# A change to a kernel

A Trainium2 kernel in raw Bass. Each change is traced through the code before it is run; then its result is given, and at the end why.

## The inputs

From the reference program:

~~~python
D_MODEL = 1024
BATCH = 1
SEQ = 1024
DEPTH = 1
GLA_HEADS = 4
GLA_KEY_DIM = D_MODEL // 2
GLA_VALUE_DIM = D_MODEL
GLA_HEAD_K = GLA_KEY_DIM // GLA_HEADS
GLA_HEAD_V = GLA_VALUE_DIM // GLA_HEADS
GATE_RANK = 16
GATE_NORMALIZER = 16.0
CHUNK = 64
POOL_GROUPS = 4
POOL_WIDTH = D_MODEL // 2
POOL_GROUP_W = POOL_WIDTH // POOL_GROUPS
POOL_OUT_GROUP_W = D_MODEL // POOL_GROUPS
POOL_WINDOWS = (2, 4, 8, 16)
N_BRANCHES = 2
D_FF = -(-8 * D_MODEL // (3 * 256)) * 256
IN_WIDTH = 2 * GLA_KEY_DIM + 2 * GLA_VALUE_DIM + 2 * GATE_RANK + POOL_WIDTH + N_BRANCHES * D_MODEL
EPS = 1e-6
ML_HEADS = 4
ML_QK = 64
ML_V = 128
ML_CONV = 4
ML_CHUNK = 64
MLA_HEADS = 8
MLA_NOPE = 64
MLA_ROPE = 32
MLA_V = 64
MLA_Q_RANK = 256
MLA_KV_RANK = 128
ROPE_THETA = 10000.0
Q_BLOCK = 128
D_FF_2 = 4 * D_MODEL
ML_WIDTH = ML_HEADS * ML_V
MLA_WIDTH = MLA_HEADS * MLA_V
MIX_WIDTH = ML_WIDTH + MLA_WIDTH
QK_COLS = 2 * ML_HEADS * ML_QK
GATE_COLS = 2 * ML_HEADS
_drawn_inputs = setup_inputs
def setup_inputs(seed=0):
    out = dict(first_inputs(seed))
    for name, value in second_inputs(seed + 1).items():
        if name != "x":
            out[name + "_2"] = value
    return out
def setup_inputs(seed=0):
    import zlib
    import numpy as np
    out = dict(_drawn_inputs(seed))
    spreads = {}
    factors = {'b_decay_fwd': 3.6,
     'b_decay_bwd': 3.493,
     'conv_b_2': 23.009,
     'q_norm_2': 6.955,
     'kv_norm_2': 4.3,
     'ml_head_norm_2': 8.0}
    for name, (base, spread) in spreads.items():
        noise = np.random.default_rng([zlib.crc32(name.encode()), seed]).standard_normal(out[name].shape)
        drawn = base * np.exp(spread * noise) if base else spread * noise
        out[name] = jnp.asarray(drawn.astype(out[name].dtype))
    for name, factor in factors.items():
        out[name] = (out[name] * factor).astype(out[name].dtype)
    return out
~~~

## The kernel

This version passes the check below. Parts that the changes do not touch are left out, as marked.

~~~python
from contextlib import ExitStack
import concourse.bass as bass
from concourse import mybir
ALU = mybir.AluOpType
ACT = mybir.ActivationFunctionType
AX = mybir.AxisListType
F32 = mybir.dt.float32
F32R = mybir.dt.float32r
I32 = mybir.dt.int32
BF16 = mybir.dt.bfloat16
P = 128
D = 1024
T = 1024
KT = D // P
HALF = 512
EPS = 1e-6
GH = 4
C = T // P
# ... lines 19 to 38 left out
U_QKV = U_IN2 + N_IN2
U_WO2 = U_QKV + 16
# ... lines 41 to 79 left out
LAST = {1: P1O - 1, 2: P1O + 3, 3: P1O + 7, 4: P2O - 1, 5: P2O + 3, 6: P2O + 7, 7: P2O + 11}
# ... lines 81 to 87 left out
    for first, versions, order in ((0, (1, 2, 3), (0, 3, 4, 1, 2, 5, 6)), (P2, (4, 5, 6, 7), ORDER)):
# ... lines 89 to 102 left out
def par(u):
    return u % 2
def nth(u):
    return u // 2 + 1
class Step:
    def __init__(self, c, s=0, i=0):
        self.c, self.s, self.i = c, s, i
    def __add__(self, k):
        return Step(self.c + k, self.s, self.i)
    def times(self, m, plus=0):
        v = self.c * m + plus
        return self.i * (self.s * m) + v if self.s else v
    @property
    def par(self):
        return self.c % 2
    def nth(self, plus=0):
        v = self.c // 2 + 1 + plus
        return self.i * (self.s // 2) + v if self.s else v
    def landed(self):
        return self.i * (8 * self.s) + LANDED[self.c] if self.s else LANDED[self.c]
# ... lines 123 to 151 left out
def two_block_kernel(nc, A, out):
# ... lines 153 to 178 left out
    with ctx:
        def sb(name, shape, dt=F32, c=ctx):
            return c.enter_context(nc.sbuf_tensor(name, shape, dt))
        S = {n: ctx.enter_context(nc.semaphore(n)) for n in SEMS}
# ... lines 183 to 199 left out
        S["r_bc_loaded"] = [ctx.enter_context(nc.semaphore(f"r_bc_loaded{i}")) for i in range(4)]
        PS = [ctx.enter_context(nc.psum_tensor(f"ps{i}", [P, T], F32)) for i in range(4)]
# ... lines 202 to 205 left out
        stage = sb("stage", [P, 2, T])
        ssq = sb("ssq", [P, T])
        rstd = sb("rstd", [P, T])
        ident = sb("ident", [P, P])
# ... lines 210 to 224 left out
        with ExitStack() as s:
# ... lines 226 to 230 left out
            ks = sb("ks", [P, T], F32, s)
# ... lines 232 to 236 left out
            wup = sb("wup", [32, 2, HALF], F32, s)
# ... lines 238 to 244 left out
        m2hi = sb("m2hi", [P, KT, T], F32R, s_m2)
        m2lo = sb("m2lo", [P, KT, T], F32R, s_m2)
        with ExitStack() as s:
            m1hi = sb("m1hi", [P, KT, T], F32R, s)
            m1lo = sb("m1lo", [P, KT, T], F32R, s)
            wpool = sb("wpool", [P, 4, 256], F32, s)
        with ExitStack() as s:
            kT = sb("kT", [P, 8, T], F32, s)
# ... lines 253 to 263 stand in the diff
            lat = sb("lat", [P, 3, T], F32, s)
            lat_r = sb("lat_r", [P, 2, T], F32, s)
            lat_s = sb("lat_s", [P, 3, T], F32, s)
            cb = sb("cb", [P, 4, T + 4], F32, s)
# ... lines 268 to 274 left out
        ophi = [at(f"op_hi{r}", [P, 4, HALF], R0 + 16 * r, F32R) for r in range(8)]
        oplo = [at(f"op_lo{r}", [P, 4, HALF], R0 + 16 * r + 8, F32R) for r in range(8)]
        fresh = [at(f"op_raw{r}", [P, 4, HALF], R0 + 16 * r + 8) for r in range(8)]
        ophi3 = [at(f"op3_hi{r}", [P, 3, HALF], R0 + 16 * r, F32R) for r in range(8)]
        oplo3 = [at(f"op3_lo{r}", [P, 3, HALF], R0 + 16 * r + 6, F32R) for r in range(8)]
        fresh3 = [at(f"op3_raw{r}", [P, 3, HALF], R0 + 16 * r + 6) for r in range(8)]
        tcomb = [at("t_comb0", [P, 4, HALF], R0 + 112), at("t_comb1", [P, 4, HALF], 40)]
# ... lines 282 to 288 left out
        first_, u2a, u2b, u3_ = [at(f"s_{n}", [P, HALF], kb) for n, kb in
                                 (("p0", R0 + 128), ("u2", R0 + 130), ("u2_of_1", R0 + 118), ("u3", 70))]
        tring = [at(f"t_ring{i}", [P, HALF], 68 + 2 * i) for i in range(2)]
        xt = [at(f"x_turned{i}", [P, T], R0 + 104 + 4 * i) for i in range(2)]
        hb0 = [at("hidden_blocks0", [P, 5, HALF], 4), at("hidden_blocks1", [P, 2, HALF], 16)]
        hb1 = [at("hidden_blocks2", [P, 6, HALF], 20), at("hidden_blocks3", [P, 1, HALF], 14)]
# ... lines 295 to 312 left out
        def load_unit(sp, u, src, nk=KT, parts=None):
            if u.c >= 2:
                sp.wait_ge(S["w_split"], u.times(1, -1))
            dst = raw[:, u.par, 0:nk * P].rearrange("p (k c) -> p k c", k=nk)
            for (a, b, s_) in parts or [(0, P, src)]:
                sp.dma_start(dst[:, :, a:b], s_).then_inc(S["w_landed"][u.par], 16)
        def split_unit(pool, u, nk=KT):
            n = nk * P
            r, h, lo = raw[:, u.par, 0:n], whi[:, u.par, 0:n], wlo[:, u.par, 0:n]
            pool.wait_ge(S["w_landed"][u.par], u.landed())
            if u.c >= 2:
                pool.wait_ge(S["unit_done"], u.times(1, -1))
# ... lines 325 to 331 stand in the diff
            elif u.c >= 2:
                pe.wait_ge(S["unit_out"][u.par], u.nth(-1))
            out = PS[u.par if pair is None else pair] if to is None else to
            ks = ks or tuple(range(nk))
            hi, lo = w or (whi[:, u.par, :], wlo[:, u.par, :])
            for k in ks:
                if wait_k:
                    wait_k(k)
                w_h, w_l = hi[:, k * P:(k + 1) * P], lo[:, k * P:(k + 1) * P]
                for n, (w, x) in enumerate(((w_h, xhi), (w_h, xlo), (w_l, xhi))):
# ... lines 342 to 349 stand in the diff
                act.wait_ge(S["sq_added"], m - 1)
            act.activation(stage[:, m % 2, :], src, ACT.Square).then_inc(S["sq_done"], 1)
        def norm_add(dve, name, k, src=None):
            m = SQ_BASE[name] + k
            sq = stage[:, m % 2, :] if src is None else src
# ... lines 355 to 363 left out
        def sum_tokens(pe, pair, tiles):
            for c in range(C):
                for k, src in enumerate(tiles):
                    mm = pe.matmul(PS[pair][:, c * P:(c + 1) * P], src[:, c * P:(c + 1) * P], ones[:, :],
                                   start=(k == 0), stop=(k == len(tiles) - 1))
            return mm
        def spread_tokens(pe, pair, diagonal):
            for b in range(2):
                mm = pe.matmul(PS[pair][:, b * HALF:(b + 1) * HALF], ones[:, :],
                               diagonal[:, b * HALF:(b + 1) * HALF], start=True, stop=True)
            return mm
        def diagonal(dve, out, i):
            return dve.tensor_tensor(by_tile(out), ident[:, :].rearrange("p (o t) -> p o t", o=1)
                                     .to_broadcast([P, C, P]), tok(i).to_broadcast([P, C, P]), ALU.mult)
        def norm_sum(pe, name, nk, ps=2):
            pe.wait_ge(S["sq_added"], SQ_BASE[name] + nk)
            sum_tokens(pe, ps, [ssq]).then_inc(S["norm_sum"], 1)
        def norm_spread(pe, name, ps=2):
            pe.wait_ge(S["norm_mean"], 3 * (NORM_AT[name] + 1))
            spread_tokens(pe, ps, ssq).then_inc(S["norm_sum"], 1)
        def norm_mean(dve, name, nk, ps=2):
            n = NORM_AT[name] + 1
            dve.wait_ge(S["norm_sum"], 2 * n - 1)
            dve.tensor_scalar(tok(0), by_tile(PS[ps][:, :])[:, :, 0:1], 1.0 / (nk * P), EPS, ALU.mult, ALU.add)\
# ... lines 388 to 397 left out
        def scale_hi(act, k, src, g, hi):
            act.activation(hi[:, k, :], src, ACT.Copy, scale=g).then_inc(S["hi_ready"], 1)
        def scale_lo(dve, at, k, src, g, hi, lo):
            dve.wait_ge(S["hi_ready"], at + k + 1)
            dve.scalar_tensor_tensor(out=lo[:, k, :], in0=src, scalar=g, in1=hi[:, k, :].bitcast(F32),
                                     op0=ALU.mult, op1=ALU.subtract).then_inc(S["lo_ready"], 1)
        OPERAND = {"mix": 0, "mix2": 8}
        def norm_act(act, name, ready, g=None, hi=None, src=acc, nk=KT, dst=rstd):
            for k in range(nk):
                ready(act, k)
                if hi is not None:
                    scale_hi(act, k, src[:, k, :], col(g, k), hi)
                norm_square(act, name, k, src[:, k, :])
            norm_root(act, name, dst[:, :])
        def norm_dve(dve, name, ready, g=None, hi=None, lo=None, src=acc, nk=KT):
            for k in range(nk):
# ... lines 414 to 424 left out
        def store_dve(dve, u, first, before, pair=None):
            dve.wait_ge(S["unit_done"], u.times(1, 1))
# ... lines 427 to 429 left out
            dve.tensor_tensor(stage[:, u.par, :], PS[u.par if pair is None else pair][:, :], rstd[:, :],
                              ALU.mult).then_inc(S["unit_out"][u.par], 1)
        def store_act(act, u, dst):
            act.wait_ge(S["unit_out"][u.par], u.nth())
            act.dma_start(dst, stage[:, u.par, :]).then_inc(S["stored"][u.par], 16)
# ... lines 435 to 442 left out
        def start_pool(pool):
            pool.memset(ident[:, :], 0.0).then_inc(S["consts_ready"], 1)
# ... lines 445 to 449 left out
            pool.affine_select(out=ident[:, :], in_=ident[:, :], compare_op=ALU.not_equal, fill=1.0, base=0,
                               pattern=[[-1, P]], channel_multiplier=1).then_inc(S["consts_ready"], 1)
            pool.affine_select(out=maskb[:, :], in_=maskb[:, :], compare_op=ALU.is_gt, fill=0.0, base=0,
                               pattern=[[-1, P]], channel_multiplier=1).then_inc(S["consts_ready"], 1)
            pool.affine_select(out=negm16[:, :], in_=negm16[:, :], compare_op=ALU.is_ge, fill=-BIG, base=0,
                               pattern=[[-1, P]], channel_multiplier=1).then_inc(S["consts_ready"], 1)
            pool.affine_select(out=ident16[:, :], in_=ident16[:, :], compare_op=ALU.not_equal, fill=1.0, base=0,
                               pattern=[[-1, P]], channel_multiplier=1).then_inc(S["consts_ready"], 1)
# ... lines 458 to 470 left out
        def start_pe(pe):
            pe.wait_ge(S["consts_ready"], N_CONST)
            for h in range(2):
# ... lines 474 to 477 left out
                for k in range(KT):
# ... lines 479 to 481 left out
                    bank = PS[n % 4 // 2][:, n % 2 * HALF:n % 2 * HALF + HALF]
                    for c in range(4):
                        tr = pe.transpose(bank[:, c * P:(c + 1) * P],
# ... lines 485 to 515 left out
        def in_pe(pe):
            def do(e, u, c0, j, r0=None):
                first = j == 0
# ... lines 519 to 591 left out
        def gla_pe(pe):
            pe.wait_ge(S["gla_loaded"], 48)
            pe.wait_ge(S["unit_out"][1], MID0 // 2)
            def z(h, d):
# ... lines 596 to 599 left out
                for b in range(2):
                    mm = pe.matmul(PS[3 - 2 * d][:, b * HALF:(b + 1) * HALF], wup[:, d, h * P:(h + 1) * P],
                                   lrT[:, b * HALF:(b + 1) * HALF], start=True, stop=True)
                mm.then_inc(S["z_ready"], 1)
            def turn_v(h):
                pe.wait_ge(S["v_loaded"], 16 * (h + 1))
                if h:
                    pe.wait_ge(S["o_gate"], 4 * h - 1)
                for half in range(2):
                    if half:
                        pe.wait_ge(S["z_min"], 2 * h + 1)
                        pe.wait_ge(S["z_log"], 6 * h + 1)
                    for c in range(4):
                        for e in range(2):
                            tr = pe.transpose(PS[2 + half][:, c * 256 + e * P:c * 256 + (e + 1) * P],
                                              gv[:, e, (4 * half + c) * P:(4 * half + c + 1) * P], ident[:, :])
                    tr.then_inc(S["vt_ready"], 1)
            def scores(h, d):
                n = 2 * h + d
                pe.wait_ge(S["qk_weighted"], 4 * n + 3)
                if d == 0 and h:
                    pe.wait_ge(S["o_gate"], 4 * h - 3)
                if d == 1:
                    pe.wait_ge(S["z_min"], n + 1)
                    pe.wait_ge(S["z_log"], 3 * n + 1)
                for c in range(C):
                    mm = pe.matmul(PS[1][:, c * P:(c + 1) * P], ks[:, c * P:(c + 1) * P],
                                   qs[:, c * P:(c + 1) * P], start=True, stop=True)
                mm.then_inc(S["sc_ready"], 1)
            def turn_k(h, d):
# ... lines 630 to 634 left out
                for c in range(C):
                    tr = pe.transpose(PS[2][:, c * P:(c + 1) * P], kd[:, c * P:(c + 1) * P], ident[:, :])
                tr.then_inc(S["kdt_ready"], 1)
            def keys_values(h, d):
                pe.wait_ge(S["kdtok_ready"], 2 * h + d + 1)
                for i, c in enumerate(order(d)[:C - 1]):
                    mm = pe.matmul(PS[3 - i // 4][:, i % 4 * 256:(i % 4 + 1) * 256], kdtok[:, c, :],
# ... lines 642 to 645 left out
            def output(h):
# ... lines 647 to 649 left out
                for e in range(2):
                    for c in range(C):
# ... lines 652 to 657 left out
                        for i, (w, x) in enumerate(terms):
                            mm = pe.matmul(o, w, x, start=(i == 0), stop=(i == len(terms) - 1))
                    mm.then_inc(S["o_ready"], 1)
            def square_sum(h):
                pe.wait_ge(S["o_norm"], 4 * h + 1)
                sum_tokens(pe, 3, [mn]).then_inc(S["o_sum"], 1)
# ... lines 664 to 694 left out
        def gla_act(act):
# ... lines 696 to 700 left out
            for h in range(GH):
                for d in range(2):
                    n = 2 * h + d
                    bias = col("b_decay_bwd" if d else "b_decay_fwd", h)
# ... lines 705 to 968 left out
                dve.tensor_tensor(a, PS[u.par][:, :], a, ALU.mult).then_inc(S["unit_out"][u.par], 1)
# ... lines 970 to 1472 left out
        def in2_pe(pe):
            pe.wait_ge(*count("s_post", posted(P1_LAST - 1, "12")))
            for j in range(N_IN2):
# ... lines 1476 to 1483 left out
                if j == 8:
                    pe.wait_ge(S["g_step"], 3 * C - 1)
                    pe.wait_ge(S["rstd_ready"], NORM_AT["mix2"] + 1)
                    for w, row in enumerate((arow, mrow)):
                        for i in range(C):
                            tr = pe.transpose(PS[2][:, 32 * w + 4 * i:32 * w + 4 * i + 4],
# ... lines 1490 to 1568 left out
        acol = small[:, 0:32]
        cq = acc[:, 3:7, :]
        RP = slice(64, 128)
        NOPE, RO, SW = slice(0, 64), slice(64, 96), slice(96, 128)
        CS, CSQ, KR, KROPE = acc[RP, 0, :], acc[RP, 1, :], acc[RP, 2, :], acc[RO, 7, :]
# ... lines 1574 to 1577 left out
        def angles(dve, part):
            if part == 0:
                dve.wait_ge(S["mla_loaded"], 32)
                dve.tensor_copy(CS, CSQ.bitcast(I32)).then_inc(S["ang_step"], 1)
                dve.wait_ge(S["ang_step"], 1)
                dve.tensor_scalar(CS, CS, ptab[RP, 0:1], None, ALU.mult).then_inc(S["ang_step"], 1)
# ... lines 1584 to 1587 left out
                dve.tensor_scalar(CSQ, CSQ, MAGIC, None, ALU.add).then_inc(S["ang_step"], 1)
                dve.wait_ge(S["ang_step"], 4)
                dve.tensor_scalar(CSQ, CSQ, MAGIC, None, ALU.subtract).then_inc(S["ang_step"], 1)
                return
            for i, part in enumerate(TWO_PI):
                dve.wait_ge(S["ang_step"], 3 + i + 2)
                dve.scalar_tensor_tensor(out=CS, in0=CSQ, scalar=-part, in1=CS,
                                         op0=ALU.mult, op1=ALU.add).then_inc(S["ang_step"], 1)
            dve.wait_ge(S["ang_step"], 8)
            dve.tensor_scalar(CSQ, CS, ptab[RP, 1:2], PI, ALU.add, ALU.min).then_inc(S["ang_step"], 1)
            dve.wait_ge(S["ang_step"], 9)
            dve.tensor_scalar(CSQ, CSQ, -PI, None, ALU.max).then_inc(S["ang_step"], 1)
# ... lines 1600 to 1608 left out
        def rope_key(dve):
            dve.wait_ge(S["rope_sin"], 1)
            dve.tensor_scalar(CS, CS, ptab[RP, 2:3], None, ALU.mult).then_inc(S["ang_step"], 1)
            dve.wait_ge(S["ang_step"], 11)
            dve.wait_ge(S["lat_loaded"], 32)
            dve.tensor_tensor(KROPE, acc[RO, 2, :], acc[RO, 0, :], ALU.mult).then_inc(S["ang_step"], 1)
            dve.tensor_tensor(acc[RO, 1, :], acc[SW, 2, :], acc[SW, 0, :], ALU.mult).then_inc(S["ang_step"], 1)
            dve.wait_ge(S["ang_step"], 13)
            dve.tensor_tensor(KROPE, KROPE, acc[RO, 1, :], ALU.add).then_inc(S["ang_step"], 1)
        def gates_sp(sp):
            sp.wait_ge(S["x_spilled"], 32)
            sp.wait_ge(S["stored"][U_IN2 % 2], stored2(0))
            sp.dma_start(CSQ.bitcast(I32), A["positions_2"].to_broadcast([64, T])).then_inc(S["mla_loaded"], 16)
# ... lines 1622 to 1628 left out
        def rows_sp(sp, first):
            for J in (first, first + 1):
# ... lines 1631 to 1633 left out
        def gates_act(act):
            act.wait_ge(S["gates_loaded"], 64)
            bf = small[0:4, 61:62]
            act.activation(lf, fz, ACT.Abs, bias=bf).then_inc(S["f_log"], 1)
            act.wait_ge(S["f_log"], 1)
            act.activation(lf, lf, ACT.Exp, scale=-1.0).then_inc(S["f_log"], 1)
            act.wait_ge(S["f_log"], 2)
            act.activation(lf, lf, ACT.Ln, bias=1.0).then_inc(S["f_log"], 1)
        def gates_dve(dve):
# ... lines 1643 to 1650 left out
            dve.tensor_tensor(lf, fz, lf, ALU.subtract).then_inc(S["m_step"], 1)
# ... lines 1652 to 1654 left out
        def rows_dve(dve, J):
            dve.wait_ge(S["m_step"], 5)
            s = slice(J * P, T)
            b = slice(J * P, (J + 1) * P)
# ... lines 1659 to 1663 left out
            dve.tensor_tensor(arow[:, b], ig[:, b], grow[:, b], ALU.subtract).then_inc(S["g_step"], 1)
            if J >= 2:
                dve.wait_ge(S["r_stored"][J % 2], 16 * (J // 2))
            dve.tensor_tensor(rrow[J % 2][:, s], grow[:, s], mrow[:, s], ALU.subtract)\
# ... lines 1668 to 1681 left out
        ROT, VTH = x4[:, 0, :], x4[:, 3, :]
# ... lines 1683 to 1685 left out
        def mla_sp(sp):
            for h in range(8):
                q0 = h * 96
                load_unit(sp, Step(U_QKV + 2 * h), None, 2, parts=[
# ... lines 1690 to 1695 stand in the diff
                split_unit(pool, Step(U_QKV + 2 * h + 1), 1)
        def vt_act(act, h):
            act.wait_ge(S["vh_t"], h + 1)
            act.activation(Vt[:, :, h, :], PS[3][:, 0:HALF].rearrange("p (c e) -> p c e", c=C), ACT.Copy)\
# ... lines 1700 to 1706 stand in the diff
                if h == 3:
                    act.wait_ge(S["mq_stored"], 64)
                act.wait_ge(S["unit_done"], uq.times(1, 1))
                act.activation(qT[NOPE, h, :], PS[uq.par][NOPE, :], ACT.Copy).then_inc(S["q_copied"], 1)
                act.wait_ge(S["unit_done"], uk.times(1, 1))
                act.activation(kT[NOPE, h, :], PS[uk.par][NOPE, :], ACT.Copy)
# ... lines 1713 to 1719 stand in the diff
            for n, (h, i) in enumerate(NQ):
                N = (i + 1) * P
                act.wait_ge(S["s_stat"], 2 * n + 2)
                if n >= 2:
                    act.wait_ge(S["pt_ready"], n - 1)
                act.activation(x4[:, n % 2, 0:N], PS[n % 2][:, 0:N], ACT.Exp, bias=sm(n, 1), scale=QK_SCALE,
# ... lines 1726 to 1735 stand in the diff
        def pt_copy(act, n):
            N = (NQ[n][1] + 1) * P
            act.wait_ge(S["pt_ready"], n + 1)
# ... lines 1739 to 1747 stand in the diff
            dve.tensor_copy(ROT[RP, :], CS).then_inc(S["cs_moved"], 1)
            dve.wait_ge(S["cs_moved"], 1)
            for h in range(8):
                uq = Step(U_QKV + 2 * h)
                q = PS[uq.par]
                dve.wait_ge(S["q_copied"], h + 1)
# ... lines 1754 to 1760 stand in the diff
                dve.wait_ge(S["q_a"], h + 1)
                dve.tensor_tensor(qT[RO, h, :], qT[RO, h, :], x4[RO, 1, :], ALU.add).then_inc(S["q_rope"], 1)
            def normalise(n):
                N = (NQ[n][1] + 1) * P
                dve.wait_ge(S["p_ready"], n + 1)
                dve.reciprocal(sm(n, 3), sm(n, 2)).then_inc(S["rs_inv"], 1)
# ... lines 1767 to 1776 stand in the diff
                dve.tensor_reduce(sm(n, 0), PS[n % 2][:, 0:N], AX.X, ALU.max).then_inc(S["s_stat"], 1)
                dve.wait_ge(S["s_stat"], 2 * n + 1)
# ... lines 1779 to 1788 stand in the diff
                pe.wait_ge(S["unit_out"][uk.par], uk.nth())
                if h:
                    pe.wait_ge(S["vh_tok"], h)
                else:
                    pe.wait_ge(S["lat_rstd"], 2)
                for c in range(C):
                    tr = pe.transpose(PS[3][:, c * 64:(c + 1) * 64], VTH[RP, c * P:(c + 1) * P],
                                      ident[RP, RP])
                tr.then_inc(S["vh_t"], 1)
            pe.wait_ge(S["latent_lo"], 3)
            for h in range(8):
                mm_unit(pe, Step(U_QKV + 2 * h), m2hi, m2lo, 2)
                if h:
# ... lines 1802 to 1813 stand in the diff
                    w = min(HALF, N - b)
                    pe.matmul(PS[n % 2][:, b:b + w], qT[0:96, h, i * P:(i + 1) * P],
                              kT[0:96, h, b:b + w], start=True, stop=True)
                mm = pe.matmul(PS[n % 2][:, N - P:N], ident16[:, :], negm16[:, :], start=False, stop=True,
                               skip_group_check=True)
                mm.then_inc(S["s_ready"], 1)
            def turn(n):
                pe.wait_ge(S["p_norm"], n + 1)
                if n:
                    pe.wait_ge(S["pt_out"], n)
                for j in range(NQ[n][1] + 1):
                    tr = pe.transpose(PS[2][:, j * P:(j + 1) * P], x4[:, n % 2, j * P:(j + 1) * P], ident[:, :])
# ... lines 1826 to 1833 stand in the diff
                    mm = pe.matmul(o, Vt[:, j, h, :], x4[:, 2 + n % 2, j * P:(j + 1) * P], start=(j == 0), stop=(j == i))
                mm.then_inc(S["pv_ready"], 1)
            scores(0)
            scores(1)
            for n in range(64):
# ... lines 1839 to 1844 stand in the diff
        NS = 4 * C
        hn, sqb, vTm = acc[:, 0, :], acc[:, 2, :], acc[:, 3, :]
# ... lines 1847 to 1852 stand in the diff
        def mlstm_sp(sp):
# ... lines 1854 to 1860 stand in the diff
                if n >= 4:
                    sp.wait_ge(S["st_w"], n - 3)
# ... lines 1863 to 1883 stand in the diff
            act.activation(omT[h % 2], omT[h % 2], ACT.Sigmoid).then_inc(S["om_sig"], 1)
        def num_act(act, h):
            act.wait_ge(S["ho_ready"], C * (h + 1))
            act.activation(sqb, PS[2][:, :], ACT.Square).then_inc(S["h_sq"], 1)
            act.activation(hn, PS[2][:, :], ACT.Copy).then_inc(S["num_copied"], 1)
        def root_act(act, h):
            act.wait_ge(S["h_step"], HS * h + 7)
            act.activation(tok(2), tok(2), ACT.Sqrt).then_inc(S["h_rstd"], 1)
# ... lines 1892 to 1904 stand in the diff
                    gate_act(act, h)
                if h and J == 2:
                    root_act(act, h - 1)
                if h and J == 5:
                    high_act(act, h - 1)
                if J == 7 and h < 3:
                    vtok_act(act, h + 1)
# ... lines 1912 to 1924 stand in the diff
                    pool.tensor_tensor(wsum[:, :], Wt[:, n % 3, :], ones[:, 0:1].to_broadcast([P, T]), ALU.mult)\
                        .then_inc(S["w_summed"], 1)
                else:
# ... lines 1928 to 1933 stand in the diff
                if step > 1:
                    dve.wait_ge(S["h_step"], HS * h + step - 1)
                if step == 1:
# ... lines 1937 to 1945 left out
                if step == 5:
                    dve.wait_ge(S["hsq_sum"], 2 * h + 1)
# ... lines 1948 to 1956 left out
                if step == 9:
                    ins = diagonal(dve, sqb, 0)
                if step == 10:
                    dve.wait_ge(S["num_copied"], h + 1)
                    dve.wait_ge(S["hsq_sum"], 2 * h + 2)
                    ins = dve.tensor_tensor(hn, PS[3][:, :], hn, ALU.mult)
                if step == 11:
                    dve.wait_ge(S["om_sig"], h + 1)
                    ins = dve.scalar_tensor_tensor(out=hn, in0=hn, scalar=col("ml_head_norm_2", h),
                                                   in1=omT[h % 2], op0=ALU.mult, op1=ALU.mult)
                ins.then_inc(S["h_step"], 1)
        def low_dve(dve, h):
            dve.wait_ge(S["mixm_hi"], h + 1)
            dve.tensor_tensor(m2lo[:, h, :], hn, m2hi[:, h, :].bitcast(F32), ALU.subtract)\
               .then_inc(S["mixm_lo"], 1)
        def mlstm_dve(dve):
            for n in range(NS):
                h, J = n // C, n % C
# ... lines 1975 to 1986 stand in the diff
                    outputs(dve, h - 1, 5, 7)
                if h and J == 2:
                    outputs(dve, h - 1, 8, 9)
                if h and J == 4:
                    outputs(dve, h - 1, 10, 11)
                if h and J == 6:
# ... lines 1993 to 2019 stand in the diff
                if J == 0:
                    pe.wait_ge(S["mv_tok"], h + 1)
                    if h:
                        pe.wait_ge(S["num_copied"], h)
                for a, b in ((J * P, HALF), (max(J * P, HALF), T)):
                    if a < b:
                        mm = pe.matmul(PS[2][:, a:b], vtok2[:, h % 2, J, :], Wt[:, n % 3, a:b],
                                       start=(J == 0), stop=(J == b // P - 1), skip_group_check=True)
                mm.then_inc(S["ho_ready"], 1)
            def denominator(h):
                pe.wait_ge(S["w_summed"], C * (h + 1))
                pe.wait_ge(S["mv_tok"], min(h + 2, 4))
# ... lines 2032 to 2063 stand in the diff
                load_unit(sp, Step(U_WO2 + j), w_out2[:, :, j * P:(j + 1) * P])
# ... lines 2065 to 2073 stand in the diff
        def wo2_act(act):
            for j in range(KT):
                u = Step(U_WO2 + j)
                act.wait_ge(S["unit_done"], u.times(1, 1))
                norm_square(act, "post_mix", j, PS[u.par][:, :])
                act.activation(acc[:, j, :], PS[u.par][:, :], ACT.Copy, scale=col("norm_post_mix_2", j))\
                   .then_inc(S["unit_out"][u.par], 1)
# ... lines 2081 to 2110 left out
        def bank(p, r):
            b = BANK[r]
            return PS[2 * (p % 2) + b // 2][:, b % 2 * HALF:(b % 2 + 1) * HALF]
# ... lines 2114 to 2136 left out
        def weight_sums(pool, p, which):
# ... lines 2138 to 2147 left out
            elif which == 2:
# ... lines 2149 to 2151 left out
                if p == 0:
                    pool.wait_ge(S["unit_done"], U_WO + KT)
                pool.tensor_tensor(s2, s1, a11, ALU.subtract).then_inc(S["sw_sum"], 1)
                pool.tensor_tensor(s3, a21, a11, ALU.subtract).then_inc(S["sw_sum"], 1)
            else:
                pool.wait_ge(*count("sw_lo", done(p, 1)))
                pool.tensor_tensor(s2, a12, s2, ALU.subtract).then_inc(S["sw_sum"], 1)
        def weight_hi(act, m):
# ... lines 2160 to 2166 left out
            if m in (0, 2):
                act.wait_ge(S["unit_done"], U_WO + KT - (1, None, 0)[m])
# ... lines 2169 to 2172 left out
            if M2 <= m < M2 + 2:
                act.wait_ge(S["unit_done"], U_END)
# ... lines 2175 to 2204 left out
        def product(pe, m):
# ... lines 2206 to 2218 left out
            for k in range(n):
                wh, wl = wshi[ring(m)][:, k * P:(k + 1) * P], wslo[ring(m)][:, k * P:(k + 1) * P]
                for i, (w, x) in enumerate(((wh, hi), (wh, lo), (wl, hi))):
                    mm = pe.matmul(out, w, x[:, k, :], start=(k == 0 and i == 0 and r < 4), stop=(k == n - 1 and i == 2),
# ... lines 2223 to 2254 left out
        def operand_load(sp, w, r):
            c = w - 1 if w < 4 else w - 4
            first = LAST[w] + 1
# ... lines 2258 to 2273 left out
        def operand_hi(act, w, r):
            first = LAST[w] + 1
            act.wait_ge(*count("op_landed", r, 16 * w))
            act.activation(hi_of(first, r)[:, :, :], fresh_of(first, r)[:, :, :], ACT.Copy).then_inc(S["op_hi"], 1)
        def operand_lo(dve, w, r):
            first = LAST[w] + 1
# ... lines 2280 to 2326 left out
        MLP = SQ_BASE["mlp"]
# ... lines 2328 to 2378 left out
        def x3_dve(dve):
# ... lines 2380 to 2384 left out
            def block_lo(n):
                r, k = (0, 4)[n // 4], n % 4
                src = acc[:, n, H1]
# ... lines 2388 to 2410 left out
            def sum_lo(n):
                r, k = (1, 2, 3, 5)[n // 4], n % 4
                src = (tcomb[1][:, k, :], tring[k % 2][:, :], tcomb[0][:, k, :], tring[k % 2][:, :])[n // 4]
# ... lines 2414 to 2452 left out
        def x3_pe(pe):
            for k in range(KT):
                pe.wait_ge(S["sq_done"], MLP + k + 1)
                for c in range(C):
                    mm = pe.matmul(PS[2][:, c * P:(c + 1) * P], stage[:, (MLP + k) % 2, c * P:(c + 1) * P],
# ... lines 2458 to 2468 left out
        def x3_turn(pe, k, also=None):
# ... lines 2470 to 2672 left out
        TURNS = [n for pair in OUT2[:3] for n in pair] + [OUT2[3][1], OUT2[3][0]]
# ... lines 2674 to 2874 left out
~~~

## The check

Each version is built for the chip and then run in the instruction-level simulator with its race detector on. The run must end, and the outputs must be finite and agree with the reference within bounds. A version can fail by a data race, a semaphore race, a deadlock, NaN or inf, wrong values, a read of memory that it has not written, or a refusal by the build. The simulator fills memory that was never written with NaN and refuses most reads of bytes that still belong to an earlier tile.

## Change 1, to the kernel above

~~~diff
--- before.py
+++ after.py
@@ -253,11 +253,11 @@
             Vt = sb("Vt", [P, C, 8, 64], F32, s)
             x4 = sb("x4", [P, 4, T], F32, s)
         with ExitStack() as s:
+            ering = sb("ering", [P, 4, T], F32, s)
+            vtok2 = sb("vtok2", [P, 2, C, P], F32, s)
+            Wt = sb("Wt", [P, 3, T], F32, s)
             qk = sb("qk", [P, 2, T], F32, s)
-            ering = sb("ering", [P, 4, T], F32, s)
-            Wt = sb("Wt", [P, 3, T], F32, s)
             wsum = sb("wsum", [P, T], F32, s)
-            vtok2 = sb("vtok2", [P, 2, C, P], F32, s)
         s_m2.close()
         with ExitStack() as s:
             lat_place = sb("lat_place", [P, 3, T], F32, s)
@@ -325,7 +325,7 @@
             pool.tensor_tensor(h, r, ones[:, 0:1].to_broadcast([P, n]), ALU.mult).then_inc(S["w_hi"], 1)
             pool.wait_ge(S["w_hi"], u.times(1, 1))
             pool.tensor_tensor(lo, r, h.bitcast(F32), ALU.subtract).then_inc(S["w_split"], 1)
-        def mm_unit(pe, u, xhi, xlo, nk=KT, wait_k=None, pair=None, to=None, ks=None, w=None):
+        def mm_unit(pe, u, xhi, xlo, nk=KT, wait_k=None, pair=None, to=None, ks=None, w=None, begin=True, end=True):
             pe.wait_ge(S["w_split"], u.times(1, 1))
             if pair is not None:
                 pe.wait_ge(S["unit_out"][(u.c - 1) % 2], nth(u.c - 1))
@@ -342,8 +342,10 @@
                     for b in range(2):
                         mm = pe.matmul(out[:, b * HALF:(b + 1) * HALF], w,
                                        x[:, k, b * HALF:(b + 1) * HALF],
-                                       start=(k == ks[0] and n == 0), stop=(k == ks[-1] and n == 2))
-            mm.then_inc(S["unit_done"], 1)
+                                       start=(begin and k == ks[0] and n == 0),
+                                       stop=(end and k == ks[-1] and n == 2))
+            if end:
+                mm.then_inc(S["unit_done"], 1)
         def norm_square(act, name, k, src):
             m = SQ_BASE[name] + k
             if m >= 2:
@@ -1690,6 +1692,11 @@
                     (0, 96, w_uq[:, :, q0:q0 + 96]), (96, 112, w_uq[:, :, q0 + 80:q0 + 96]),
                     (112, 128, w_uq[:, :, q0 + 64:q0 + 80])])
                 load_unit(sp, Step(U_QKV + 2 * h + 1), w_ukv[:, :, h * P:(h + 1) * P], 1)
+                if h == 0:
+                    sp.wait_ge(S["unit_done"], U_QKV)
+                    sp.wait_ge(S["ang_step"], 14)
+                    sp.dma_start(kT[RO, :, :], KROPE.rearrange("p (o t) -> p o t", o=1).to_broadcast([32, 8, T]))\
+                      .then_inc(S["kr_copied"], 16)
         def mla_pool(pool):
             for h in range(8):
                 split_unit(pool, Step(U_QKV + 2 * h), 2)
@@ -1700,7 +1707,6 @@
                .then_inc(S["vh_tok"], 1)
         def mla_act(act):
             act.wait_ge(S["unit_done"], U_QKV)
-            act.wait_ge(S["ang_step"], 14)
             act.wait_ge(S["cs_moved"], 1)
             for h in range(8):
                 uq, uk = Step(U_QKV + 2 * h), Step(U_QKV + 2 * h + 1)
@@ -1713,7 +1719,6 @@
                 if h:
                     act.wait_ge(S["vh_t"], h)
                 act.activation(VTH[RP, :], PS[uk.par][RP, :], ACT.Copy).then_inc(S["unit_out"][uk.par], 1)
-                act.activation(kT[RO, h, :], KROPE, ACT.Copy).then_inc(S["kr_copied"], 1)
                 if h:
                     vt_act(act, h - 1)
             vt_act(act, 7)
@@ -1726,10 +1731,11 @@
                                accum_out=sm(n, 2)).then_inc(S["p_ready"], 1)
                 if n:
                     pt_copy(act, n - 1)
-                if n > 1 and (n - 2) % 16 == 15:
-                    mixa(act, (n - 2) // 16)
+                if n > 1 and (n - 2) % 16 in (11, 15):
+                    mixa(act, 2 * ((n - 2) // 16) + (n - 2) % 16 // 15)
+                if n >= 58 and n < 62:
+                    log_weight_act(act, n - 58)
             pt_copy(act, 63)
-            mixa(act, 3)
         def sm(n, what):
             c = 40 + 5 * (n % 2) + what
             return small[:, c:c + 1]
@@ -1739,9 +1745,18 @@
             if n >= 2:
                 act.wait_ge(S["pv_ready"], n - 1)
             act.activation(x4[:, 2 + n % 2, 0:N], PS[2][:, 0:N], ACT.Copy).then_inc(S["pt_out"], 1)
-        def mixa(act, pair):
-            act.wait_ge(S["pv_ready"], 16 * (pair + 1))
-            act.activation(m2hi[:, 4 + pair, :], PS[3][:, :], ACT.Copy).then_inc(S["mixa_hi"], 1)
+        def half_of(q):
+            t = slice(q % 2 * HALF, q % 2 * HALF + HALF)
+            return 4 + q // 2, t, PS[3][:, t]
+        def mixa(act, q):
+            k, t, bank = half_of(q)
+            act.wait_ge(S["pv_ready"], 16 * (q // 2) + (12, 16)[q % 2])
+            act.activation(m2hi[:, k, t], bank, ACT.Copy).then_inc(S["mixa_hi"], 1)
+        def mixa_low(dve, q):
+            k, t, bank = half_of(q)
+            dve.wait_ge(S["mixa_hi"], q + 1)
+            dve.tensor_tensor(m2lo[:, k, t], bank, m2hi[:, k, t].bitcast(F32), ALU.subtract)\
+               .then_inc(S["mixa_lo"], 1)
         def mla_dve(dve):
             dve.wait_ge(S["unit_done"], U_QKV)
             dve.wait_ge(S["ang_step"], 11)
@@ -1754,7 +1769,7 @@
                 if h:
                     dve.wait_ge(S["q_rope"], h)
                 if h == 7:
-                    dve.wait_ge(S["kr_copied"], 8)
+                    dve.wait_ge(S["kr_copied"], 16)
                 dve.tensor_tensor(qT[RO, h, :], q[RO, :], ROT[RO, :], ALU.mult).then_inc(S["q_a"], 1)
                 dve.tensor_tensor(x4[RO, 1, :], q[SW, :], ROT[SW, :], ALU.mult).then_inc(S["unit_out"][uq.par], 1)
                 dve.wait_ge(S["unit_out"][uq.par], uq.nth())
@@ -1767,10 +1782,6 @@
                 dve.wait_ge(S["rs_inv"], n + 1)
                 dve.tensor_scalar(x4[:, n % 2, 0:N], x4[:, n % 2, 0:N], sm(n, 3), None, ALU.mult)\
                    .then_inc(S["p_norm"], 1)
-            def mixa_low(pair):
-                dve.wait_ge(S["mixa_hi"], pair + 1)
-                dve.tensor_tensor(m2lo[:, 4 + pair, :], PS[3][:, :], m2hi[:, 4 + pair, :].bitcast(F32),
-                                  ALU.subtract).then_inc(S["mixa_lo"], 1)
             for n, (h, i) in enumerate(NQ):
                 N = (i + 1) * P
                 dve.wait_ge(S["s_ready"], n + 1)
@@ -1779,10 +1790,9 @@
                 dve.tensor_scalar(sm(n, 1), sm(n, 0), -QK_SCALE, None, ALU.mult).then_inc(S["s_stat"], 1)
                 if n:
                     normalise(n - 1)
-                if n > 1 and (n - 2) % 16 == 15:
-                    mixa_low((n - 2) // 16)
+                if n > 2 and (n - 3) % 16 in (11, 15):
+                    mixa_low(dve, 2 * ((n - 3) // 16) + (n - 3) % 16 // 15)
             normalise(63)
-            mixa_low(3)
         def mla_pe(pe):
             def turn_values(h):
                 uk = Step(U_QKV + 2 * h + 1)
@@ -1802,12 +1812,14 @@
                     turn_values(h - 1)
                 mm_unit(pe, Step(U_QKV + 2 * h + 1), m2hi[:, 2:3, :], m2lo[:, 2:3, :], 1)
             turn_values(7)
-            pe.wait_ge(S["q_rope"], 8)
-            pe.wait_ge(S["kr_copied"], 8)
-            pe.wait_ge(S["vh_tok"], 8)
+            for u in (U_QKV + 14, U_QKV + 15):
+                pe.wait_ge(S["unit_out"][par(u)], Step(u).nth())
+            pe.wait_ge(S["kr_copied"], 16)
             def scores(n):
                 h, i = NQ[n]
                 N = (i + 1) * P
+                if i == 0:
+                    pe.wait_ge(S["q_rope"], h + 1)
                 if n >= 2:
                     pe.wait_ge(S["p_ready"], n - 1)
                 for b in range(0, N, HALF):
@@ -1826,8 +1838,10 @@
                 tr.then_inc(S["pt_ready"], 1)
             def values(n):
                 h, i = NQ[n]
-                if n % 16 == 0 and n:
-                    pe.wait_ge(S["mixa_lo"], n // 16)
+                if n == 0:
+                    pe.wait_ge(S["vh_tok"], 8)
+                if n % 16 in (0, 4) and n > 4:
+                    pe.wait_ge(S["mixa_lo"], 2 * (n // 16) - (1, 0)[n % 16 // 4])
                 pe.wait_ge(S["pt_out"], n + 1)
                 o = PS[3][h % 2 * 64:h % 2 * 64 + 64, i * P:(i + 1) * P]
                 for j in range(i + 1):
@@ -1839,6 +1853,10 @@
                 if n + 2 < 64:
                     scores(n + 2)
                 turn(n)
+                if n == 62:
+                    weight_scores(pe, 0)
+                if n == 63:
+                    turn_v(pe, 0)
                 if n:
                     values(n - 1)
             values(63)
@@ -1847,6 +1865,8 @@
         omT = [acc[:, 4, :], acc[:, 5, :]]
         HS = 11
         def om_sp(sp, h):
+            if h:
+                sp.wait_ge(S["om_sig"], h)
             if h >= 2:
                 sp.wait_ge(S["h_step"], HS * (h - 1))
             sp.dma_start(omT[h % 2], proj2[(8 + h) * P:(9 + h) * P, :]).then_inc(S["om_loaded"], 16)
@@ -1854,7 +1874,7 @@
             sp.wait_ge(S["mq_stored"], 64)
             sp.dma_start(stage[:, 0, :], mq_d[0:P, :]).then_inc(S["qk_back"], 16)
             sp.dma_start(stage[:, 1, :], mq_d[2 * P:3 * P, :]).then_inc(S["qk_back"], 16)
-            sp.wait_ge(S["mixa_lo"], 4)
+            sp.wait_ge(S["s_ready"], 32)
             sp.dma_start(vTm, proj2[4 * P:5 * P, :]).then_inc(S["mv_loaded"], 16)
             for n in range(NS):
                 h, J = n // C, n % C
@@ -1863,21 +1883,24 @@
                 sp.dma_start(ering[:, n % 4, J * P:T],
                              r_d[J * 4 + h:J * 4 + h + 1, J * P:T].to_broadcast([P, T - J * P]))\
                   .then_inc(S["r_bc_loaded"][n % 4], 16)
-                if J == 2 and h < 3:
+                if J == 3 and h < 3:
                     sp.wait_ge(S["mv_t"], h + 1)
                     sp.dma_start(vTm, proj2[(5 + h) * P:(6 + h) * P, :]).then_inc(S["mv_loaded"], 16)
-                if n == 2:
+                if n == 3:
+                    sp.wait_ge(S["pv_ready"], 64)
                     om_sp(sp, 0)
                     for i in range(2):
                         sp.dma_start(qk[:, i, :], mq_d[(2 * i + 1) * P:(2 * i + 2) * P, :])\
                           .then_inc(S["qk_back"], 16)
                 if J == 7 and h < 3:
                     om_sp(sp, h + 1)
+        def turned_at(h):
+            return PS[3] if h else PS[1]
         def vtok_act(act, h):
             act.wait_ge(S["mv_t"], h + 1)
             if h >= 2:
                 act.wait_ge(S["ho_ready"], C * (h - 1))
-            act.activation(vtok2[:, h % 2, :, :], PS[3][:, :].rearrange("p (c e) -> p c e", c=C), ACT.Copy)\
+            act.activation(vtok2[:, h % 2, :, :], turned_at(h)[:, :].rearrange("p (c e) -> p c e", c=C), ACT.Copy)\
                .then_inc(S["mv_tok"], 1)
         def gate_act(act, h):
             act.wait_ge(S["om_loaded"], 16 * (h + 1))
@@ -1892,13 +1915,18 @@
         def high_act(act, h):
             act.wait_ge(S["h_step"], HS * h + 11)
             act.activation(m2hi[:, h, :], hn, ACT.Copy).then_inc(S["mixm_hi"], 1)
+        def log_weight_act(act, n):
+            h, J = n // C, n % C
+            act.wait_ge(S["r_bc_loaded"][n % 4], 16 * (n // 4 + 1))
+            act.activation(ering[:, n % 4, J * P:T], ering[:, n % 4, J * P:T], ACT.Exp,
+                           bias=acol[:, 4 * J + h:4 * J + h + 1]).then_inc(S["st_exp"], 1)
         def mlstm_act(act):
             vtok_act(act, 0)
+            mixa(act, 7)
             for n in range(NS):
                 h, J = n // C, n % C
-                act.wait_ge(S["r_bc_loaded"][n % 4], 16 * (n // 4 + 1))
-                act.activation(ering[:, n % 4, J * P:T], ering[:, n % 4, J * P:T], ACT.Exp,
-                               bias=acol[:, 4 * J + h:4 * J + h + 1]).then_inc(S["st_exp"], 1)
+                if n >= 4:
+                    log_weight_act(act, n)
                 if h and J == 0:
                     num_act(act, h - 1)
                 if J == 2:
@@ -1912,13 +1940,11 @@
             for part in (num_act, root_act, high_act):
                 part(act, 3)
         def mlstm_pool(pool):
-            for n in range(NS):
+            def add(n):
                 h, J = n // C, n % C
-                pool.wait_ge(S["st_w"], n + 1)
-                blk = Wt[:, n % 3, J * P:(J + 1) * P]
-                pool.affine_select(out=blk, in_=blk, compare_op=ALU.is_ge, fill=0.0, base=0,
-                                   pattern=[[1, P]], channel_multiplier=-1).then_inc(S["w_ready"], 1)
                 pool.wait_ge(S["w_ready"], n + 1)
+                if n == 0:
+                    pool.wait_ge(S["pv_ready"], 64)
                 if J == 0:
                     if h:
                         pool.wait_ge(S["den_ready"], h)
@@ -1928,6 +1954,15 @@
                     pool.wait_ge(S["w_summed"], n)
                     pool.tensor_tensor(wsum[:, J * P:T], wsum[:, J * P:T], Wt[:, n % 3, J * P:T], ALU.add)\
                         .then_inc(S["w_summed"], 1)
+            for n in range(NS):
+                J = n % C
+                pool.wait_ge(S["st_w"], n + 1)
+                blk = Wt[:, n % 3, J * P:(J + 1) * P]
+                pool.affine_select(out=blk, in_=blk, compare_op=ALU.is_ge, fill=0.0, base=0,
+                                   pattern=[[1, P]], channel_multiplier=-1).then_inc(S["w_ready"], 1)
+                if n:
+                    add(n - 1)
+            add(NS - 1)
         def outputs(dve, h, first, last):
             den, em = by_tile(PS[3][:, :])[:, :, 0:1], emcol[:, h:32:4].rearrange("p (c o) -> p c o", o=1)
             for step in range(first, last + 1):
@@ -1975,12 +2010,16 @@
                 s = slice(J * P, T)
                 dve.wait_ge(S["st_exp"], n + 1)
                 dve.wait_ge(S["st_ready"], n + 1)
+                if n == 2:
+                    dve.wait_ge(S["pv_ready"], 64)
                 if n >= 3:
                     dve.wait_ge(S["ho_ready"], n - 2)
                     dve.wait_ge(S["w_summed"], n - 2)
                 dve.scalar_tensor_tensor(out=Wt[:, n % 3, s], in0=PS[n % 2][:, s], scalar=0.125,
                                          in1=ering[:, n % 4, s], op0=ALU.mult, op1=ALU.mult)\
                    .then_inc(S["st_w"], 1)
+                if n == 1:
+                    mixa_low(dve, 7)
                 if h and J == 0:
                     outputs(dve, h - 1, 1, 4)
                 if h and J == 1:
@@ -1993,27 +2032,43 @@
                     low_dve(dve, h - 1)
             outputs(dve, 3, 1, HS)
             low_dve(dve, 3)
+        def turn_v(pe, h):
+            pe.wait_ge(S["mv_loaded"], 16 * (h + 1))
+            if h == 0:
+                pe.wait_ge(S["p_ready"], 64)
+            if h == 1:
+                pe.wait_ge(S["mixa_lo"], 8)
+            if h >= 2:
+                pe.wait_ge(S["h_step"], HS * (h - 2) + 10)
+            for c in range(C):
+                tr = pe.transpose(turned_at(h)[:, c * P:(c + 1) * P], vTm[:, c * P:(c + 1) * P], ident[:, :])
+            tr.then_inc(S["mv_t"], 1)
+        def weight_scores(pe, n):
+            h, J = n // C, n % C
+            hp = slice(h % 2 * 64, h % 2 * 64 + 64)
+            src = stage if h < 2 else qk
+            if n == 0:
+                pe.wait_ge(S["qk_back"], 32)
+                pe.wait_ge(S["p_ready"], 63)
+            if n == 1:
+                pe.wait_ge(S["mv_tok"], 1)
+            if n == 2 * C:
+                pe.wait_ge(S["qk_back"], 64)
+            if n >= 2:
+                pe.wait_ge(S["st_w"], n - 1)
+            for a, b in ((J * P, HALF), (max(J * P, HALF), T)):
+                if a < b:
+                    mm = pe.matmul(PS[n % 2][:, a:b], src[hp, 1, J * P:(J + 1) * P],
+                                   src[hp, 0, a:b], start=True, stop=True)
+            mm.then_inc(S["st_ready"], 1)
+        def square_sum(pe, h):
+            pe.wait_ge(S["h_sq"], h + 1)
+            pe.wait_ge(S["h_step"], HS * h + 2)
+            sum_tokens(pe, 3, [sqb]).then_inc(S["hsq_sum"], 1)
+        def scale_out(pe, h):
+            pe.wait_ge(S["h_step"], HS * h + 9)
+            spread_tokens(pe, 3, sqb).then_inc(S["hsq_sum"], 1)
         def mlstm_pe(pe):
-            def turn_v(h):
-                pe.wait_ge(S["mv_loaded"], 16 * (h + 1))
-                if h >= 2:
-                    pe.wait_ge(S["h_step"], HS * (h - 2) + 10)
-                for c in range(C):
-                    tr = pe.transpose(PS[3][:, c * P:(c + 1) * P], vTm[:, c * P:(c + 1) * P], ident[:, :])
-                tr.then_inc(S["mv_t"], 1)
-            def scores(n):
-                h, J = n // C, n % C
-                hp = slice(h % 2 * 64, h % 2 * 64 + 64)
-                src = stage if h < 2 else qk
-                if n == 2 * C:
-                    pe.wait_ge(S["qk_back"], 64)
-                if n >= 2:
-                    pe.wait_ge(S["st_w"], n - 1)
-                for a, b in ((J * P, HALF), (max(J * P, HALF), T)):
-                    if a < b:
-                        mm = pe.matmul(PS[n % 2][:, a:b], src[hp, 1, J * P:(J + 1) * P],
-                                       src[hp, 0, a:b], start=True, stop=True)
-                mm.then_inc(S["st_ready"], 1)
             def numerator(n):
                 h, J = n // C, n % C
                 pe.wait_ge(S["w_ready"], n + 1)
@@ -2032,32 +2087,20 @@
                 if h == 3:
                     pe.wait_ge(S["h_step"], HS * 2 + 10)
                 sum_tokens(pe, 3, [wsum]).then_inc(S["den_ready"], 1)
-            def square_sum(h):
-                pe.wait_ge(S["h_sq"], h + 1)
-                pe.wait_ge(S["h_step"], HS * h + 2)
-                sum_tokens(pe, 3, [sqb]).then_inc(S["hsq_sum"], 1)
-            def scale_out(h):
-                pe.wait_ge(S["h_step"], HS * h + 9)
-                spread_tokens(pe, 3, sqb).then_inc(S["hsq_sum"], 1)
-            turn_v(0)
-            pe.wait_ge(S["qk_back"], 32)
-            scores(0)
-            scores(1)
+            weight_scores(pe, 1)
             for n in range(NS):
                 h, J = n // C, n % C
                 if h and J == 1:
-                    square_sum(h - 1)
+                    square_sum(pe, h - 1)
                 if h and J == 4:
-                    scale_out(h - 1)
+                    scale_out(pe, h - 1)
                 if J == 6 and h < 3:
-                    turn_v(h + 1)
+                    turn_v(pe, h + 1)
                 numerator(n)
                 if n + 2 < NS:
-                    scores(n + 2)
+                    weight_scores(pe, n + 2)
                 if J == C - 1:
                     denominator(h)
-            square_sum(3)
-            scale_out(3)
         def wo2_sp(sp):
             sp.wait_ge(S["mixm_lo"], 4)
             for j in range(2, KT):
@@ -2065,9 +2108,24 @@
                 for k in (range(j - 2, j - 1) if j < KT - 1 else range(KT - 3, KT)):
                     sp.dma_start(xr[:, k, :], x2_d[k * P:(k + 1) * P, :]).then_inc(S["x_back"][k // 4], 16)
         def wo2_pe(pe):
-            for j in range(KT):
-                if j == 0:
-                    pe.wait_ge(S["mixm_lo"], 4)
+            def late(k):
+                if k < 4:
+                    pe.wait_ge(S["mixm_lo"], k + 1)
+                if k == 6:
+                    square_sum(pe, 3)
+                if k == 1:
+                    scale_out(pe, 3)
+            def late2(k):
+                if k < 4:
+                    pe.wait_ge(S["mixm_lo"], k + 1)
+            first, second = Step(U_WO2), Step(U_WO2 + 1)
+            pe.wait_ge(S["st_w"], NS)
+            pe.wait_ge(S["mixa_lo"], 8)
+            mm_unit(pe, first, m2hi, m2lo, ks=(4, 5, 6, 7, 0, 1, 2), wait_k=late, end=False)
+            mm_unit(pe, second, m2hi, m2lo, ks=(4, 5, 6, 7), end=False)
+            mm_unit(pe, first, m2hi, m2lo, ks=(3,), wait_k=late2, begin=False)
+            mm_unit(pe, second, m2hi, m2lo, ks=(0, 1, 2, 3), begin=False)
+            for j in range(2, KT):
                 mm_unit(pe, Step(U_WO2 + j), m2hi, m2lo)
             norm_sum(pe, "post_mix", KT)
             norm_spread(pe, "post_mix")
~~~

### Trace

1. The hunks in order.
- SBUF: the mLSTM stack becomes `ering`, `vtok2`, `Wt`, `qk`, `wsum`.
- `mm_unit`: gains `begin`/`end`, which gate `start`, `stop` and `unit_done`.
- `mla_sp`/`mla_act`: one DMA fills `kT[RO]`, `kr_copied` goes to 16, and ACT drops its `ang_step` wait.
- `mixa`/`mixa_low`: eight halves, one PSUM bank each.
- `mla_pe`: start waits become `unit_out`, `kr_copied`, per-head `q_rope`, and `vh_tok` at `values(0)`.
- Early work: `log_weight_act` 0..3, `weight_scores` 0 and `turn_v` 0 move inside MLA.
- mLSTM: `vTm` loads earlier, `om_sp` waits `om_sig`, pool adds lag by one, PE helpers are hoisted.
- `wo2_pe`: two units are split over k, with `square_sum(3)` and `scale_out(3)` inside.

2. Overlay. Each T row is 4 KiB. The earlier stack printed is kT 0-32, Vt 32-48, x4 48-64 KiB. The new one is `ering` 0-16, `vtok2` 16-24, `Wt` 24-36, `qk` 36-44, `wsum` 44-48. The two scopes open at the same point, so `ering` slots cover kT heads 0-3, `vtok2` heads 4-5, `Wt` slots 0 and 1 heads 6 and 7, and `Wt` slot 2, `qk` and `wsum` cover Vt. The sum is unchanged.

3. Can `ering` overwrite live kT? SP waits `S["s_ready"], 32`. The half schedule (12 and 16 of 16) fits a row order with h = n//8; NQ itself is left out. On that order scores 0..31 are heads 0-3, so all readers are done. `vTm = acc[:, 3, :]` loads after the same wait. Where qT lies is not printed; the wait `if h == 7: kr_copied` before `qT[RO, 7]` fits qT sharing acc, and then acc 3 is head 3, also finished.

4. Other slots. `vtok_act(0)` follows `mv_t` 1, whose `turn_v` waited `p_ready` 64, so every score is done. `Wt[0]` is written by DVE after `normalise(63)`, which waited `p_ready` 64. `Wt[2]` at n=2 waits `pv_ready` 64; `qk` loads after `sp.wait_ge(S["pv_ready"], 64)`; `wsum` in `add(0)` waits the same. Vt is covered by those three lines.

5. KROPE DMA. Source `[32, T]` becomes `[32, 8, T]` with a repeated source, which the Trainium skill allows; the destination names each element once. SP waits `unit_done` U_QKV (the guard ACT used for kT) and `ang_step` 14. Could SP block DVE's `rope_key`? The old ACT waited on 14 before any `q_copied`, so `rope_key` did not depend on those later QKV loads that need a `q_copied`, and likely not on the few loads ahead of them. DVE overwrites `qT[RO, 7]` only after `kr_copied` 16, and PE waits 16 before scores.

6. ACT without `ang_step` 14. It now writes `[NOPE]` rows, kT, VTH and Vt, while `rope_key` touches partitions 64-127. Does a later `qT[RO, 1]` write hit the read of `acc[RO, 1]`? Both are DVE, in queue order, and `cs_moved` from a later DVE instruction is waited on first. The strict FIFO of that engine stands behind it.

7. Scores start. PS[0] and PS[1] must be drained: `unit_out` for U_QKV+14 comes from DVE's `q[SW]` read, after `q_copied`; that for U_QKV+15 comes from ACT's VTH copy, after the kT copy. `q_rope` h+1 covers qT. PS[3] is written first by `values(0)`, behind `vh_tok` 8. The `x4` rows used by rope are rewritten only after `s_stat`, later on DVE.

8. Halves. ACT n=13: q=0, `pv_ready` 12; n=17: q=1, 16; n=29: q=2, 28; n=61: q=6, 60. DVE follows at n=14, 18, 62. PE `values(16)` waits `mixa_lo` 1, `values(20)` waits 2, `values(52)` waits 6. Each half is 512 fp32, one bank, so PE may write the other half. Does n=13 hang? `values(11)` at PE trip 12 needs `pt_out` 12 (ACT n=12), and `turn(12)` before it needs `p_norm` 13 (DVE n=13, before its next item). It proceeds.

9. The tail of MLA. Trip 62: `weight_scores(0)` waits `p_ready` 63, after Exp 62 read PS[0]. Trip 63: `turn(63)` needs `p_norm` 64; `turn_v(0)` writes PS[1] after `p_ready` 64; `values(62)` needs `pt_out` 63, given at ACT n=63. ACT then does `pt_copy(63)` (`pv_ready` 62 is available), `vtok_act(0)`, `mixa(7)` on `pv_ready` 64. `values(63)` needs only `pt_out` 64. `weight_scores(1)` waits `mv_tok` 1, so PS[1] is free. DVE n=1 then runs `mixa_low(7)`, and `turn_v(1)` waits `mixa_lo` 8 before PS[3]. `numerator(0)` reuses PS[2] after PE's own `pt_out` 64.

10. SP circularity. At n=3 it issues the ering load, then waits `mv_t` 1, loads `vTm`, waits `pv_ready` 64 and loads om and qk. ACT's `log_weight_act` 0..3 needs only loads already issued. `gate_act(0)` at ACT n=2 then gets `om_loaded` 16. `om_sp(1)` at n=7 needs `om_sig` 1, already reachable; `om_sp(2)` at n=15 needs `om_sig` 2 (ACT n=10) and `h_step` 11 (DVE n=12). No cycle.

11. Semaphore counts. `qk_back` 32 is consumed by PE before `pv_ready` 64, which gates the last two increments. `om_loaded` loads are now one at a time by `om_sig`, `mv_loaded` by `mv_t`, and `r_bc_loaded` has four semaphores behind `st_w`. No wait can be met by a different DMA.

12. Pool lag. Select n precedes `add(n-1)`. DVE n=3 wants `w_summed` 1, which is `add(0)` at pool trip 1. At PE trip 7, `denominator(0)` needs `add(7)`, at pool trip 8, needing `st_w` 9; DVE n=8 needs `st_ready` 9 (PE trip 6) and `w_summed` 6. `add(8)` waits `den_ready` 1. The last is `add(NS - 1)`. All counts close.

13. wo2. The first unit has k 4,5,6,7,0,1,2 with start only at k=4; the reopened k=3 has start false and stop true. The second runs 4-7, then 0-3. Their banks differ, PS[0] and PS[1], drained by `st_w` 32. The split of the second needs `unit_done` U_WO2 only, so leaving the first open does not stall it. `unit_done` still rises first, then second. `square_sum(3)` at k=6 needs `h_step` 35, reachable after `den_ready` 4; `scale_out(3)` at k=1 needs 42, which follows `hsq_sum` 7. `mixm_lo` 1..3 come from DVE by n=30, and 4 after `scale_out`. `wo2_act` writes acc 0 only after k=3 waited `mixm_lo` 4, so `hn` is done.

14. Weighing. No step left a fault. The riskiest new access is the early `ering` load over kT, closed by `sp.wait_ge(S["s_ready"], 32)`, given the row order of NQ; `Wt[2]` and `wsum` rest on `pv_ready` 64. Remaining doubt lies in left-out lines: NQ, the place of qT, and fixed-address overlays. The forecast is a pass.

Verdict before the run: it passes the check (chance of passing: 83 in 100).

### Result

The version passed the check. It also gave the right result on a Trainium2 chip.

## Why change 1 passed

A near version failed with a semaphore race:

~~~text
SemaphoreRace: SP (I-760) increments semaphore 196:om_loaded from 16 to 32 and is not ordered after Activation (I-4991)'s wait for it >= 16, which can be met by SP (I-749) (incremented it to 16) and also by this update: on hardware the wait may pass after either.
~~~

From that version to this one:

~~~diff
--- before.py
+++ after.py
@@ -1866,4 +1866,6 @@
         HS = 11
         def om_sp(sp, h):
+            if h:
+                sp.wait_ge(S["om_sig"], h)
             if h >= 2:
                 sp.wait_ge(S["h_step"], HS * (h - 1))
~~~

The place where the near version broke is the `om_loaded` count, shared by the loads of all heads. `gate_act(act, 0)` waits for 16, and `om_sp(sp, 1)` issues the next load.

Before the change, an indirect chain kept them apart. At n = 7 SP waits `st_w` 4, which needs `st_exp` 4, and ACT's fourth Exp came after `gate_act(0)` at n = 2. Now `log_weight_act` runs trips 0 to 3 ahead of `mlstm_act`, so `st_w` 4 no longer implies that the gate's wait has passed.

The near version lacked any other link. Its message shows SP raising `om_loaded` "from 16 to 32", not ordered after Activation's wait for 16. By the counts, that is most likely the head 1 load against `gate_act(0)`. The lines `if h:` and `sp.wait_ge(S["om_sig"], h)` restore the order, because the Sigmoid that gives `om_sig` follows that wait. Later heads still have the old chain: at n = 15, `st_w` 12 needs Exp 11, after the gate at n = 10.

The rule that decides the case is in the message. The Trainium skill's DMA page gives the hardware reason: two DMAs in flight on one semaphore can fill a count before the first has landed.

The trace in hindsight. The forecast was right. Step 11 decided it: `om_loaded` loads are "one at a time by om_sig". Step 10 showed that the added wait makes no cycle. The trace did not say why the wait became necessary, namely that Exps 0 to 3 moved ahead of the gate, and step 14 ranked the `ering` load as riskier.

Step 3 rested on a guessed NQ order and place of qT, and step 6 on the unprinted place of `rope_key`. The run reported no fault there, which settles those doubts for this version as run.

To carry over. When work that signals is moved ahead of a wait on the same engine, recheck which later DMA increments were held back only through that signal. Where a wait counts only the earlier of successive loads that share a DMA semaphore, put the later load behind a wait on the earlier load's completion or on its consumer, directly or through a chain of waits.
